# A change to a kernel

A Trainium2 kernel in raw Bass. Each change is traced through the code before it is run; then its result is given, and at the end why.

## The inputs

From the reference program:

~~~python
D_MODEL = 2048
BATCH = 1
SEQ = 512
DEPTH = 1
CTX_LEN = 256
GRID_W = 64
MIX_WIDTH = D_MODEL
A_WIDTH = MIX_WIDTH // 2
A_HEADS = 8
A_HEAD_DIM = A_WIDTH // A_HEADS
A_CHUNK = 128
B_WIDTH = MIX_WIDTH - A_WIDTH
B_HEADS = 8
B_HEAD_DIM = B_WIDTH // B_HEADS
HALF_B = B_HEADS // 2
B_CHUNK = 64
D_FF = 4 * D_MODEL
IN_COLS = 2 * A_WIDTH + 5 * B_WIDTH
EPS = 1e-6
kernel_name = "hybrid_gmlp_hgrn2_dit_layer"
_drawn_inputs = setup_inputs
def setup_inputs(seed: int = 0) -> dict:
    key = jax.random.key(seed)
    ks = jax.random.split(key, 19)
    nrm = jax.random.normal
    d = D_MODEL
    return {
        "x": nrm(ks[0], (BATCH, SEQ, d), jnp.float32),
        "c": nrm(ks[1], (BATCH, d), jnp.float32),
        "ctx": nrm(ks[2], (BATCH, CTX_LEN, d), jnp.float32),
        "c_ctx": nrm(ks[3], (d,), jnp.float32),
        "w_ada": nrm(ks[4], (DEPTH, d, 6 * d), jnp.float32) * d ** -0.5,
        "b_ada": 0.02 * nrm(ks[5], (DEPTH, 6 * d), jnp.float32),
        "norm1_gain": 1.0 + 0.05 * nrm(ks[6], (DEPTH, d), jnp.float32),
        "w_in": nrm(ks[7], (DEPTH, d, IN_COLS), jnp.float32) * d ** -0.5,
        "gmlp_w_s": nrm(ks[8], (DEPTH, A_HEADS, A_CHUNK, A_CHUNK), jnp.float32) * A_CHUNK ** -0.5,
        "gmlp_b_s": 1.0 + 0.05 * nrm(ks[9], (DEPTH, A_HEADS, A_CHUNK), jnp.float32),
        "gmlp_v_gain": 1.0 + 0.05 * nrm(ks[10], (DEPTH, A_HEADS, A_HEAD_DIM), jnp.float32),
        "hgrn_lb_logits": 0.1 * nrm(ks[11], (DEPTH + 1, 2, B_WIDTH), jnp.float32),
        "hgrn_o_gain": 1.0 + 0.05 * nrm(ks[12], (DEPTH, B_HEADS, B_HEAD_DIM), jnp.float32),
        "w_out": nrm(ks[13], (DEPTH, MIX_WIDTH, d), jnp.float32) * MIX_WIDTH ** -0.5,
        "norm2_gain": 1.0 + 0.05 * nrm(ks[14], (DEPTH, d), jnp.float32),
        "w_ff1": nrm(ks[15], (DEPTH, d, D_FF), jnp.float32) * d ** -0.5,
        "w_ff2": nrm(ks[16], (DEPTH, D_FF, d), jnp.float32) * D_FF ** -0.5,
        "final_gain": 1.0 + 0.05 * nrm(ks[17], (d,), jnp.float32),
    }
def setup_inputs(seed=0):
    import zlib
    import numpy as np
    out = dict(_drawn_inputs(seed))
    spreads = {}
    factors = {'ctx': 4.505,
     'c_ctx': 4.182,
     'gmlp_b_s': 3.442,
     'gmlp_v_gain': 3.547,
     'hgrn_lb_logits': 3.096,
     'hgrn_o_gain': 4.019}
    for name, (base, spread) in spreads.items():
        noise = np.random.default_rng([zlib.crc32(name.encode()), seed]).standard_normal(out[name].shape)
        drawn = base * np.exp(spread * noise) if base else spread * noise
        out[name] = __import__('jax').numpy.asarray(drawn.astype(out[name].dtype))
    for name, factor in factors.items():
        out[name] = (out[name] * factor).astype(out[name].dtype)
    return out
~~~

## The kernel

This version passes the check below. Parts that the changes do not touch are left out, as marked.

~~~python
from contextlib import ExitStack
import concourse.bass as bass
from concourse import mybir
F32 = mybir.dt.float32
F32R = mybir.dt.float32r
U8 = mybir.dt.uint8
ACT = mybir.ActivationFunctionType
ALU = mybir.AluOpType
AX = mybir.AxisListType
P = 128
D = 2048
KT = D // P
SEQ, CTX = 512, 256
TT, CT = SEQ // P, CTX // P
HEADS = 8
ROWS, GRID_W = 8, 64
DFF = 8192
BLOCKS = 8
# ... lines 19 to 22 left out
KB = 1024
# ... lines 24 to 30 left out
U_OUT = U_GV + 16
U_MLP = U_OUT + 32
PAIRS = 4 * BLOCKS
U_RING = U_MLP + 8
# ... lines 35 to 41 stand in the diff
CHAIN = ("x", "y", "x", "z", "x", "z", "x")
TARGET = ((0, 0), (0, 0), (1, 0), (1, 1), (1, 1), (1, 0), (0, 1))
FINAL = ((0, 0), (1, 1), (1, 0), (0, 1))
DVE_CUTS = U_CTX_V
CHUNKS = 4
STEP_SLOTS = {0: [0, 1], 2: [2], 3: [3], 4: [4], 5: [5], 6: [6], 7: [7], 8: [8], 10: [9], 12: [10], 15: [11]}
def build(nc, ctx_x, x, w_stream, w_ada, cols, small, masks, bs_row, final_row, ws_t, out):
    with ExitStack() as stack:
# ... lines 50 to 63 left out
        h_hi = fixed("h_hi", [P, KT, SEQ], F32R)
        h_lo = fixed("h_lo", [P, KT, SEQ], F32R)
        x_tok = nc.alloc_sbuf_tensor_at("x_tok", [P, TT, D], F32, offset=r1)
        x_turned = nc.alloc_sbuf_tensor_at("x_turned", [P, KT, SEQ], F32, offset=r1 + 32 * KB)
# ... lines 68 to 83 left out
        def work(name, kb, shape, dt=F32):
            return nc.alloc_sbuf_tensor_at(name, shape, dt, offset=w0 + int(kb * KB))
# ... lines 86 to 102 left out
        prep_tmp = work("prep_tmp", 88, [P, 2, SEQ])
# ... lines 104 to 112 left out
        v_cols = work("v_cols", 0, [P, 2, SEQ])
        mix = work("mix", 0, [P, KT, SEQ])
        q_sb = work("q_sb", 48, [P, SEQ])
        sig = work("sig", 50, [P, 2, SEQ])
        g_sb = work("g_sb", 54, [P, SEQ])
        tot = work("tot", 56, [P, 2, 1024])
        kq = work("kq", 64, [P, 4, SEQ])
        yy = kq[:, 0:2]
        xx = kq[:, 2:4]
        k_meet = work("k_meet", 97, [P, SEQ])
        q_meet = work("q_meet", 95, [P, SEQ])
        ksum = work("ksum", 72, [P, SEQ])
# ... lines 125 to 132 left out
        g_tmp = work("g_tmp", 64, [P, 2, 512])
        x_res = work("x_res", 68, [P, TT, D])
        ws = work("ws", 100, [P, HEADS, P])
        bs = work("bs", 104, [P, HEADS, P])
# ... lines 137 to 144 stand in the diff
        first_hi = work("first_hi", 4, [P, 2, UNIT], F32R)
        first_lo = work("first_lo", 12, [P, 2, UNIT], F32R)
        third_hi = work("third_hi", 84, [P, 2, UNIT], F32R)
        third_lo = work("third_lo", 92, [P, 2, UNIT], F32R)
        comb_r = work("comb", 52, [P, 3, 2, KT // 2, SEQ // 2], F32R)
        comb_raw = [work(f"comb_raw{c}", 60 + 16 * c, [P, KT // 2, SEQ // 2])[:] for c in range(3)]
        comb_s1 = work("comb_s1", 100, [P, KT // 2, SEQ // 2])
# ... lines 152 to 156 left out
        hid_r = work("hid", 52, [P, PRODUCTS, 4, 2, SEQ // 2], F32R)
        hid = hid_r[:].bitcast(F32)
        y = nc.alloc_sbuf_tensor_at("y", [P, TT, D], F32, offset=r1)
        x_mid = nc.alloc_sbuf_tensor_at("x_mid", [P, TT, D], F32, offset=r1 + 32 * KB)
# ... lines 161 to 164 left out
        hid_kept = nc.dram_tensor("hid_kept", [BLOCKS, 4, P, PRODUCTS, SEQ], F32).ap()
        x_kept = nc.dram_tensor("x_kept", [SEQ, D], F32).ap()
# ... lines 167 to 170 left out
        hi_done, lo_done, unit_used = sem("hi_done"), sem("lo_done"), sem("unit_used")
# ... lines 172 to 207 left out
        part_kept, joined, rect, squared = sem("part_kept"), sem("joined"), sem("rect"), sem("squared")
        relu_made, hid_made, half_step, half_hi, half_ready = sem("relu_made"), sem("hid_made"), sem("half_step"), sem("half_hi"), sem("half_ready")
        hid_stored, x_stored, g2_stored = sem("hid_stored"), sem("x_stored"), sem("g2_stored")
        raw2_landed = [sem(f"raw2_landed{i}") for i in range(4)]
        hid_landed = [sem(f"hid_landed{i}") for i in range(PRODUCTS)]
        sum_made, lo2_done, y_added = sem("sum_made"), sem("lo2_done"), sem("y_added")
        rows_landed, gated, x_made, x_scaled, norm_act = sem("rows_landed"), sem("gated"), sem("x_made"), sem("x_scaled"), sem("norm_act")
        last_squared, last_total, last_root, last_rstd = sem("last_squared"), sem("last_total"), sem("last_root"), sem("last_rstd")
# ... lines 216 to 226 left out
        def landed_of(o, g):
            return (raw2_landed[o], 16 * g + 16) if o < 4 else (raw_landed[o - 4], 16 * g + (4 * U_RING + 16))
        def operand_w(par, i):
            slot = (14 * par + i) % 4
            return (w2_hi[:, slot], w2_lo[:, slot]) if slot < 2 else (w_hi[:, slot - 2], w_lo[:, slot - 2])
        def turned_bank(kt):
            return (kt % 4) + (4 if kt // 4 == 1 else 2 if kt // 4 == 3 else 0)
        def first_w(u):
# ... lines 235 to 240 stand in the diff
                return comb_r[:, c, 0, k], comb_r[:, c, 1, k]
            kt, half_of = {0: (k, EARLY), 1: (8 + k, EARLY), 4: (k, LATE), 5: (8 + k, LATE)}[p]
            return h_hi[:, kt, half_of], h_lo[:, kt, half_of]
# ... lines 244 to 248 left out
        def _(sp):
            def load_ada1(n):
# ... lines 251 to 253 left out
                src = w_ada[k * P:(k + 1) * P, 0:4096].rearrange("p (s c) -> p s c", s=2)[:, :, 512 * j:512 * (j + 1)]
                sp.dma_start(ada1_w[:, n % 8], src).then_inc(ada1_landed[n % 8], 16)
# ... lines 256 to 264 left out
            def load_ada2(n, m, dst=ada_w):
                if not (isinstance(n, int) and n == 0 and m < 2):
                    sp.wait_ge(ada_summed, 16 * n + 2 * m - 2)
                src = w_ada[2 * m * P:(2 * m + 2) * P, bass.ds(4096 + 512 * n, 512)]
                sp.dma_start(dst[:, m % 2], src.rearrange("(t p) c -> p t c", p=P)).then_inc(ada_landed[m % 2], 16)
# ... lines 270 to 315 left out
            with sp.Fori(0, 2) as k:
                m = 0
                for u in range(12):
                    load_unit(3 * k + (U_OUT // 4 + 2 + u // 4), u % 4)
                    for _ in range(2 if u % 3 == 2 else 1):
# ... lines 321 to 327 stand in the diff
            def load_hid(b, p):
                src = hid_kept[bass.ds(b, 1), :, :, p].rearrange("a k p c -> p (a k) c")
                sp.dma_start(hid[:, p].rearrange("p k h c -> p k (h c)"), src).then_inc(hid_landed[p], 16)
# ... lines 331 to 340 left out
            def load_operand(g, o):
                landed = raw2_landed[o] if o < 4 else raw_landed[o - 4]
                sp.dma_start(raw_of(o), w_stream[bass.ds(8 * g + (U_RING + o), 1)].rearrange("a p n -> (a p) n")).then_inc(landed, 16)
# ... lines 344 to 353 left out
            for o in (B11, B11 + 1, B22, B22 + 1):
                sp.wait_ge(lo_done, U_RING - 7 + o)
# ... lines 356 to 360 left out
            def f1_loads(g):
# ... lines 362 to 379 left out
                if g == F1_GROUPS - 1:
                    sp.wait_ge(hid_stored, 16 * 4)
                    sp.wait_ge(unit_used, 14 * g + U_RING + 6)
# ... lines 383 to 387 left out
                if g == F1_GROUPS - 1:
                    load_hid(0, 1)
                    sp.wait_ge(unit_used, 14 * g + U_RING + 8)
# ... lines 391 to 394 left out
                    if (g - 1) % 3 == 0:
                        load_ada3(q + 7)
            for g in range(F1_GROUPS):
# ... lines 398 to 404 stand in the diff
            def next_hid(g, b, p):
                sp.wait_ge(unit_used, 14 * g + (U_RING + 2 * p + 2))
                load_hid(b, p)
# ... lines 408 to 413 left out
            group_loads(F1_GROUPS, 1)
            store_pair(PAIRS - 1)
            sp.dma_start(g2_kept.rearrange("(k p) -> p k", p=P), mod2[:, 3], allow_slow_non_contiguous=True).then_inc(g2_stored, 16)
            sp.wait_ge(x_stored, 16 * TT)
            group_loads(F1_GROUPS + 1, 2)
            sp.wait_ge(hid_stored, 16 * PAIRS)
            with sp.Fori(2, BLOCKS - 1) as g:
                group_loads(g + F1_GROUPS, g + 1)
# ... lines 422 to 424 left out
            group_loads(BLOCKS - 1 + F1_GROUPS, 0)
            for t in range(TT):
                sp.dma_start(x_mid[:, t], x_kept[t * P:(t + 1) * P, :]).then_inc(rows_landed, 16)
            with sp.Fori(BLOCKS, F2_GROUPS - 1) as g:
                group_loads(g + F1_GROUPS, g - (BLOCKS - 1))
# ... lines 430 to 434 left out
        def _(pool):
            def lo_unit(q, r):
                pool.wait_ge(hi_done, 4 * q + r + 1)
                pool.tensor_tensor(w_lo[:, r % 2], raw[:, r], w_hi[:, r % 2].bitcast(F32), ALU.subtract).then_inc(lo_done, 1)
# ... lines 439 to 447 left out
            for u in range(6):
                hi, lo = first_w(u)
                pool.wait_ge(hi_done, U_MLP + u + 1)
                pool.tensor_tensor(lo, raw[:, u % 4], hi.bitcast(F32), ALU.subtract).then_inc(lo_done, 1)
# ... lines 452 to 454 left out
        def _(act):
# ... lines 456 to 462 left out
            def hi_unit(q, r, static=False):
                if not (static and q == 0 and r < 2):
                    act.wait_ge(unit_used, 4 * q + r - 1)
                act.wait_ge(raw_landed[r], 16 * q + 16)
                act.activation(w_hi[:, r % 2], raw[:, r], ACT.Copy).then_inc(hi_done, 1)
            def hi_next(u0, q, j):
                hi_unit(q + (u0 // 4 + (j + 2) // 4), (j + 2) % 4)
            def token_out(t):
                for g in (0, 2):
                    act.wait_ge(token_turned, 4 * t + g + 1)
                    act.activation(turned_into(t, g), bank[(4 * t + g) % 6][:].rearrange("p (k c) -> p k c", c=P), ACT.Copy).then_inc(turned_act, 1)
            act.wait_ge(ones_ready, 2)
            for t in range(TT + CT):
# ... lines 476 to 478 left out
                act.activation(junk_in[:], token_tile(t), ACT.Square, accum_out=stat[:, t:t + 1]).then_inc(sumsq, 1)
# ... lines 480 to 593 left out
            for j in range(16):
# ... lines 595 to 597 left out
                if j % 2 == 1:
                    act.wait_ge(unit_used, U_GU + j + 1)
                    act.activation(mix[:, j // 2], bank[(j // 2) % 4][:], ACT.Gelu_apprx_tanh).then_inc(u_read, 1)
            def gate_row_out(g, row):
                for c in range(4):
                    act.wait_ge(row_done, 4 * g + c + 1)
                    act.activation(row[:, c * 512:(c + 1) * 512], bank[4 + c][:], ACT.Copy).then_inc(row_read, 1)
# ... lines 605 to 607 left out
            def gv_out(c, t):
                act.wait_ge(unit_used, U_GV + 8 * c + 8)
# ... lines 610 to 620 left out
            def row_squares(c):
                for t in range(TT):
# ... lines 623 to 627 left out
                    act.activation(sq_junk[:], x_res[:, t, c * 512:(c + 1) * 512], ACT.Square,
                                   accum_out=stat[:, 36 + 4 * t + c:37 + 4 * t + c]).then_inc(part_squared, 1)
            def keep_turned(c):
                for kt in range(4 * c, 4 * c + 4):
                    act.wait_ge(turned, min(kt + 1, 13))
                    act.activation(x_t[:, kt], bank[turned_bank(kt)], ACT.Copy).then_inc(xt_kept, 1)
            def first_hi_unit(u):
                act.wait_ge(raw_landed[u % 4], 16 * (U_MLP // 4 + u // 4) + 16)
                if u < 4:
                    act.wait_ge(unit_used, U_OUT + 6 if u < 2 else U_MLP + u - 3)
                else:
                    act.wait_ge(x_stored, 16 * TT)
                act.activation(first_w(u)[0], raw[:, u % 4], ACT.Copy).then_inc(hi_done, 1)
            def second_hi_unit(u):
                act.wait_ge(raw_landed[u % 4], 16 * (U_MLP // 4 + 1) + 16)
                act.wait_ge(unit_used, U_MLP + u - 3)
                act.activation(w_hi[:, u % 2], raw[:, u % 4], ACT.Copy).then_inc(hi_done, 1)
            def split(i):
# ... lines 646 to 650 left out
                act.activation(h_hi[:, kt], mix[:, kt], ACT.Copy).then_inc(split_hi, 1)
            act.wait_ge(head_out, HEADS)
            act.wait_ge(unit_used, U_OUT)
# ... lines 654 to 680 left out
                act.activation(h_hi[:, kt], x_t[:, kt], ACT.Identity, bias=mod2[:, 1, kt:kt + 1]).then_inc(prep_hi, 1)
                if kt in (2, 3, 11, 13):
                    first_hi_unit({2: 2, 3: 3, 11: 4, 13: 5}[kt])
            act.wait_ge(prep_lo, KT)
# ... lines 685 to 695 stand in the diff
                if i in (0, 1, 2, 3, 12, 13):
                    landed, count = landed_of(o, g)
                    act.wait_ge(landed, count)
                else:
                    act.wait_ge(sum_made, 8 * g + {4: 2, 5: 4, 6: 1, 7: 3, 8: 7, 9: 8, 10: 5, 11: 6}[i])
                act.activation(operand_w(par, i)[0], raw_of(o), ACT.Copy).then_inc(hi_done, 1)
            relu(0, 0, U_MLP + 3, True)
            relu(1, 1, U_MLP + 4, True)
            def comb_round(n, dst, src, made):
                act.wait_ge(comb_made, made)
                act.activation(dst, src, ACT.Copy).then_inc(comb_hi, 8)
            def comb_round_biased(dst, src, bias):
# ... lines 708 to 749 stand in the diff
                if this and i == 12:
                    act.wait_ge(joined, 3 * g + 1)
                    rectify(g, 0, part[2], part[2])
            second_hi_unit(6)
# ... lines 754 to 762 left out
            operand_hi(0, 0, 2)
            relu(3, 3, U_MLP + 8)
            operand_hi(0, 0, 3)
# ... lines 766 to 772 stand in the diff
            for g in range(1, F1_GROUPS + 1):
                for i in range(14):
                    operand_hi(g, g % 2, i)
# ... lines 776 to 782 stand in the diff
                    for i in range(14):
                        operand_hi(2 * k + (F1_GROUPS + n), 1 - n, i)
            def last_squares(k, n):
                i, j = FINAL[k % 4]
                act.wait_ge(x_made, k + 1)
                if k:
# ... lines 789 to 795 stand in the diff
                act.wait_ge(x_scaled, 7 if i else 8)
                act.activation(y[:, t], y[:, t], ACT.Copy, scale=stat[:, 10 + t:11 + t]).then_inc(norm_act, 1)
            def last_sqrt(i):
                act.wait_ge(last_total, 2 - i)
                act.activation(stat[:, 10 + 2 * i:12 + 2 * i], stat[:, 10 + 2 * i:12 + 2 * i], ACT.Sqrt, bias=stat[:, 63:64], scale=1.0 / D).then_inc(last_root, 1)
            for g in range(BLOCKS, F2_GROUPS):
                for i in range(14):
                    operand_hi(g + F1_GROUPS, (g + 1) % 2, i)
# ... lines 804 to 813 left out
        def _(dve):
# ... lines 815 to 819 left out
            dve.tensor_scalar(B1_COL[:, KT:2 * KT], B1_COL[:, KT:2 * KT], 1.0, None, ALU.add).then_inc(b1_ready, 1)
            dve.wait_ge(ident_landed, 16)
            halves = ident[:].rearrange("p (h s r) -> p h s r", h=2, s=2)
            dve.tensor_tensor(pick[:], halves[:, 0, :, 0:2], halves[:, 1, :, 0:2], ALU.add).then_inc(pick_ready, 1)
# ... lines 824 to 827 left out
            for t in range(TT + CT):
# ... lines 829 to 831 left out
                dve.tensor_scalar(token_tile(t), token_tile(t), stat[:, t:t + 1], None, ALU.mult).then_inc(normed, 1)
# ... lines 833 to 835 left out
            def modulation(j):
# ... lines 837 to 844 left out
                dve.tensor_tensor(mod1[:, :, ks], sums, bias, ALU.add).then_inc(mod1_ready, 1)
                dve.wait_ge(mod1_ready, j + 1)
                dve.tensor_tensor(mod1[:, 1, ks], mod1[:, 1, ks], N1_COL[:, ks].unsqueeze(2).to_broadcast([P, 4, 2]), ALU.mult).then_inc(mod1_step, 1)
                dve.wait_ge(mod1_step, j + 1)
            def in_dve(m):
                kt, w = m // 2, m % 2
                src, hi, lo, n = (x_turned, h_hi, h_lo, SEQ) if w == 0 else (c_turned_in, c_hi, c_lo, CTX)
                if m >= 2:
                    dve.wait_ge(in_lo, m - 1)
                dve.tensor_scalar(prep_tmp[:, w, 0:n], src[:, kt], mod1[:, 1, kt, w:w + 1], mod1[:, 0, kt, w:w + 1], ALU.mult, ALU.add).then_inc(in_tmp, 1)
                dve.wait_ge(in_tmp, m + 1)
                dve.wait_ge(in_hi, m + 1)
                dve.tensor_tensor(lo[:, kt], prep_tmp[:, w, 0:n], hi[:, kt].bitcast(F32), ALU.subtract).then_inc(in_lo, 1)
# ... lines 858 to 866 left out
            for i in range(2):
                dve.tensor_tensor(lbt[:, 1 + i], lbl[:, i], lbt[:, 0], ALU.subtract).then_inc(lb_step, 1)
            dve.wait_ge(lb_exp, 1)
            dve.tensor_tensor(lbt[:, 0], lbt[:, 1], lbt[:, 2], ALU.add).then_inc(lb_ready, 1)
# ... lines 871 to 873 left out
            dve.tensor_tensor(lb[:].rearrange("p a b -> p (a b)"), lbt[:, 2], lbt[:, 0], ALU.mult).then_inc(lb_ready, 1)
            dve.wait_ge(lb_ready, 4)
            dve.tensor_scalar(oml[:], lb[:], -1.0, 1.0, ALU.mult, ALU.add).then_inc(lb_ready, 1)
            def cut(h, i):
                dve.wait_ge(hi_done, 4 * h + (U_CTX_HEADS + 2 + i + 1))
                dve.tensor_tensor(w_lo[:, i % 2], raw[:, (2 + i) % 4], w_hi[:, i % 2].bitcast(F32), ALU.subtract).then_inc(lo_done, 1)
            dve.wait_ge(lo_done, DVE_CUTS)
            for i in range(10):
                dve.wait_ge(hi_done, U_CTX_V + i + 1)
                dve.tensor_tensor(w_lo[:, i % 2], raw[:, i % 4], w_hi[:, i % 2].bitcast(F32), ALU.subtract).then_inc(lo_done, 1)
            def c_head_dve(h, first):
                for d in range(2):
# ... lines 886 to 890 left out
                    dve.tensor_scalar(c_f[:, d], c_sig[:, d], oml[:, d, bass.ds(h, 1)], lb[:, d, bass.ds(h, 1)], ALU.mult, ALU.add).then_inc(c_step, 1)
                    dve.wait_ge(c_step, 4 * h + 2 * d + 1)
                    dve.tensor_scalar(c_k[:, d], c_f[:, d], -1.0, 1.0, ALU.mult, ALU.add).then_inc(c_step, 1)
                n = CTX
                dve.tensor_tensor_scan(c_decay[:, 0, n - 2::-1], c_f[:, 0, n - 1:0:-1], c_f[:, 0, 0:n - 1], 1.0, ALU.mult, ALU.bypass).then_inc(c_scan, 1)
# ... lines 896 to 953 left out
            def meet(L):
                for dst, first, step in ((k_meet, 0, 3), (q_meet, 1, 1)):
                    dims = [[4 * SEQ, P], [2 * L, SEQ // (2 * L)], [step * SEQ + L, 2]] + ([[1, L]] if L > 1 else [])
                    src = bass.AP(kq, first * SEQ, dims)
# ... lines 958 to 961 left out
                    ins = dve.tensor_copy(dst, src)
# ... lines 963 to 970 left out
            def grow(h, i):
                L = 1 << (i - 1)
# ... lines 973 to 981 left out
                for a, half in ((xx, 1), (yy, 0)):
                    a = a.rearrange("p d (b two l) -> p d b two l", two=2, l=L)
                    f = t[:, :, :, 1 - half]
                    if L == 1:
                        ins = dve.tensor_tensor(a[:, :, :, half, 0], a[:, :, :, half, 0], f, ALU.mult)
                    else:
                        ins = dve.tensor_tensor(a[:, :, :, half], a[:, :, :, half], f.unsqueeze(3).to_broadcast([P, 2, SEQ // (2 * L), L]), ALU.mult)
# ... lines 989 to 994 left out
            def states(h):
                dve.wait_ge(kv_done, h + 1)
                dve.wait_ge(tot_ready, 7 * h + 7)
                for i in range(3):
                    for d in range(2):
                        c = i if d == 0 else 3 - i
                        before = s_ctx[:, bass.ds(h, 1), d].rearrange("p a v -> p (a v)") if i == 0 else state[:, d, i - 1]
# ... lines 1002 to 1012 left out
            def head_result(h, scanned):
# ... lines 1014 to 1016 left out
                src, g = bank[7][:], g_sb[:]
                if scanned:
                    dst, g = (a.rearrange("p (r c) -> p c r", c=GRID_W) for a in (dst, g))
                    src = src.rearrange("p (c r) -> p c r", r=ROWS)
# ... lines 1021 to 1052 left out
            def gv_squares(c, t0=0, t1=TT):
                for t in range(t0, t1):
# ... lines 1055 to 1058 left out
                    dve.tensor_tensor(g_tmp[:, t % 2], gv[:, c, t], gv[:, c, t], ALU.mult).then_inc(gv_step, 1)
                    dve.wait_ge(gv_step, n + 1)
                    dve.tensor_reduce(rs[:, t], g_tmp[:, t % 2].rearrange("p (h d) -> p h d", d=P), AX.X, ALU.add).then_inc(gv_step, 1)
            def gv_norm(c):
# ... lines 1063 to 1065 left out
                for t in range(TT):
                    v = gv[:, c, t].rearrange("p (h d) -> p h d", d=P)
                    dve.tensor_tensor(v, v, rs[:, t].unsqueeze(2).to_broadcast([P, 4, P]), ALU.mult).then_inc(gv_ready, 1)
            def mixing(c):
                for i in range(4):
# ... lines 1071 to 1076 left out
                    dve.scalar_tensor_tensor(g_tmp[:, i % 2].rearrange("p (n t) -> p n t", t=P), bank[4 * c + i][:].rearrange("p (n t) -> p n t", t=P),
                                             VG_COL[:, h:h + 1], bs[:, h].unsqueeze(1).to_broadcast([P, TT, P]), ALU.mult, ALU.add).then_inc(mixed_step, 1)
                    dve.wait_ge(mixed_step, h + 1)
                    dve.tensor_tensor(mix[:, h], mix[:, h], g_tmp[:, i % 2], ALU.mult).then_inc(mix_a_ready, 1)
# ... lines 1081 to 1085 left out
            def split(i):
                kt = (i + 8) % KT
                dve.wait_ge(split_hi, i + 1)
                dve.tensor_tensor(h_lo[:, kt], mix[:, kt], h_hi[:, kt].bitcast(F32), ALU.subtract).then_inc(split_lo, 1)
# ... lines 1090 to 1103 left out
            def first_residual(c):
                for t in range(TT):
                    n = 4 * c + t
                    dve.wait_ge(out_done, 3 * c + t + 1) if t < 3 else dve.wait_ge(unit_used, U_OUT + 8 * (c + 1))
                    if n >= 2:
                        dve.wait_ge(x_res_ready, n - 1)
                    dve.tensor_tensor(g_tmp[:, n % 2], bank[4 * (c % 2) + t][:], g1_row[:, c * 512:(c + 1) * 512], ALU.mult).then_inc(out_tmp, 1)
                    dve.wait_ge(out_tmp, n + 1)
                    dve.tensor_tensor(x_res[:, t, c * 512:(c + 1) * 512], x_res[:, t, c * 512:(c + 1) * 512], g_tmp[:, n % 2], ALU.add).then_inc(x_res_ready, 1)
# ... lines 1113 to 1128 left out
            dve.tensor_scalar(mod2[:, 2], mod2[:, 2], 1.0, None, ALU.add).then_inc(mod2_step, 1)
            dve.wait_ge(mod2_step, 1)
            dve.tensor_tensor(mod2[:, 2], mod2[:, 2], N2_COL, ALU.mult).then_inc(mod2_step, 1)
            first_residual(3)
            dve.wait_ge(part_squared, 16)
            dve.tensor_reduce(stat[:, 6:10], stat[:, 36:52].rearrange("p (t c) -> p t c", c=4), AX.X, ALU.add).then_inc(total_squared, 1)
            dve.wait_ge(root, TT + CT + 1)
            dve.reciprocal(stat[:, 6:10], stat[:, 6:10]).then_inc(rstd, 1)
            def scale_turned(kt):
                dve.wait_ge(xt_kept, kt + 1)
                dve.scalar_tensor_tensor(x_t[:, kt], x_t[:, kt], mod2[:, 2, kt:kt + 1], bank[6], ALU.mult, ALU.mult).then_inc(scaled, 1)
            dve.wait_ge(rstd_row, 1)
            dve.wait_ge(mod2_step, 2)
            scale_turned(0)
            for kt in range(KT):
                if kt + 1 < KT:
# ... lines 1145 to 1173 stand in the diff
                    return
                if at == 0 and g % 3 == 1 and n > 12:
                    ada2_take(n - 1, 7)
                if n < 16:
                    for i in range(first + at, first + at + (2 if first == 0 and at == 4 else 1)):
                        ada3_part(16 * (n - 12) + i)
            def ada3_part(q):
# ... lines 1181 to 1183 left out
                if i == 0:
                    dve.tensor_scalar(ada_acc3[:], ada_w3[:, q % 2], c, None, ALU.mult).then_inc(ada_summed, 1)
                else:
                    dve.wait_ge(ada_summed, 16 * n + i)
                    dve.scalar_tensor_tensor(ada_acc3[:], ada_w3[:, q % 2], c, ada_acc3[:], ALU.mult, ALU.add).then_inc(ada_summed, 1)
            def f1_chain(par, c):
                return two_banks[{"x": (2, 1)[par], "y": 3, "z": 0}[c]][:, :, 0:SEQ // 2]
            def join(g, n, dst, src):
                dve.wait_ge(part_kept, 3 * g + (1, 3, 2)[n])
                dve.wait_ge(unit_used, 14 * g + (U_RING + (4, 10, 12)[n]))
                dst = dst.rearrange("p (h c) -> p h c", h=2)
                dve.tensor_tensor(dst, src, dst, ALU.add).then_inc(joined, 1)
            def operand_low(g, par, i):
                dve.wait_ge(hi_done, 14 * g + (U_RING + i + 1))
                hi, lo = operand_w(par, i)
                dve.tensor_tensor(lo, raw_of(OPERAND[i // 2] + i % 2), hi.bitcast(F32), ALU.subtract).then_inc(lo2_done, 1)
            def sum_t3(g, h):
# ... lines 1201 to 1203 left out
                dve.tensor_tensor(raw_of(B12 + h), raw_of(B22 + h), raw_of(B12 + h), ALU.subtract).then_inc(sum_made, 1)
            def sum_t2(g, h):
                dve.wait_ge(sum_made, 8 * g + (1 + 2 * h))
                dve.wait_ge(lo2_done, 14 * g + (1 + h))
                dve.tensor_tensor(raw_of(B11 + h), raw_of(B12 + h), raw_of(B11 + h), ALU.add).then_inc(sum_made, 1)
            def sum_t4(g, h):
                dve.wait_ge(sum_made, 8 * g + (2 + 2 * h))
                dve.wait_ge(lo2_done, 14 * g + (3 + h))
                dve.tensor_tensor(raw_of(B21 + h), raw_of(B21 + h), raw_of(B11 + h), ALU.subtract).then_inc(sum_made, 1)
            def sum_t1(g, h):
                dve.wait_ge(sum_made, 8 * g + (5 + h))
                dve.wait_ge(lo2_done, 14 * g + (5 + h))
                dve.tensor_tensor(raw_of(B11 + h), raw_of(B22 + h), raw_of(B11 + h), ALU.subtract).then_inc(sum_made, 1)
            def chain_banks(par, p):
                return two_banks[{"x": (2, 1)[par], "y": 3, "z": 0}[CHAIN[p]]]
            def add_y(g, par, n, p, first=False):
                i, j = TARGET[p]
                dst = tile_pair(y, n, i, j)
                dve.wait_ge(unit_used, 14 * g + (U_RING + 2 * p + 2))
                if first and p in (0, 2, 3, 6):
                    dve.tensor_copy(dst, chain_banks(par, p)[:]).then_inc(y_added, 1)
                else:
                    dve.wait_ge(y_added, 7 * g + (p - 7 * F1_GROUPS))
                    dve.tensor_tensor(dst, chain_banks(par, p)[:], dst, ALU.add).then_inc(y_added, 1)
# ... lines 1228 to 1234 left out
            def f1_dve(g, par):
                operand_low(g, par, 3)
                if g:
                    half_low(2 * g)
                else:
                    half_sums(1)
# ... lines 1241 to 1243 left out
                if g == 0:
                    half_low(1)
                sum_t4(g, 0)
                operand_low(g, par, 5)
                if g == 0:
                    comb_low_biased(24, h_lo[:, lo_rows, LATE], comb_s1[:], h_hi[:, lo_rows, LATE], comb_bias[:])
                ada3_step(g, 1)
                sum_t4(g, 1)
# ... lines 1252 to 1257 stand in the diff
                operand_low(g, par, 8)
# ... lines 1259 to 1272 stand in the diff
                operand_low(g + 1, 1 - par, 0)
                operand_low(g + 1, 1 - par, 1)
                join(g, 2, part[1], f1_chain(par, "z"))
# ... lines 1276 to 1278 left out
                half_sums(2 * g + 2)
                sum_t3(g + 1, 1)
            def group_dve(g, par, n, first=False, after=True, late=None, scaled=None):
                operand_low(g, par, 3)
                if late == PAIRS - 2:
                    half_low(late)
                elif late is not None:
# ... lines 1286 to 1299 stand in the diff
                operand_low(g, par, 8)
                add_y(g, par, n, 2, first)
                operand_low(g, par, 9)
# ... lines 1303 to 1329 left out
            def final_parts(k):
                n, (i, j) = k // 4, FINAL[k % 4]
                row = lambda r: r[:, 1024 * j + 512 * n:1024 * j + 512 * n + 512].unsqueeze(1).to_broadcast([P, 2, 512])
                return tile_pair(y, n, i, j), tile_pair(x_mid, n, i, j), row
            def final_gate(k):
# ... lines 1335 to 1338 left out
                dve.tensor_tensor(yp, yp, row(g2_row), ALU.mult).then_inc(gated, 1)
            def final_add(k):
                yp, xp, row = final_parts(k)
                dve.wait_ge(gated, k + 1)
                dve.tensor_tensor(xp, xp, yp, ALU.add).then_inc(x_made, 1)
            def final_scale(k):
                yp, xp, row = final_parts(k)
                dve.wait_ge(x_made, k + 1)
                dve.tensor_tensor(yp, xp, row(fin_row), ALU.mult).then_inc(x_scaled, 1)
# ... lines 1348 to 1351 left out
            def last_sum(i):
                dve.wait_ge(last_squared, 14 if i else 16)
                dve.tensor_reduce(stat[:, 10 + 2 * i:12 + 2 * i], stat[:, 36 + 8 * i:44 + 8 * i].rearrange("p (t c) -> p t c", c=4), AX.X, ALU.add).then_inc(last_total, 1)
# ... lines 1355 to 1357 left out
            def last_row(i, t):
                dve.wait_ge(last_rstd, 2 - i)
                dve.wait_ge(x_scaled, 7 if i else 8)
                dve.tensor_scalar(y[:, t], y[:, t], stat[:, 10 + t:11 + t], None, ALU.mult).then_inc(norm_dve, 1)
# ... lines 1362 to 1364 left out
            def comb_low(made, dst, src, hi):
                dve.wait_ge(comb_hi, made)
                dve.tensor_tensor(dst, src, hi.bitcast(F32), ALU.subtract).then_inc(comb_ready, 8)
            def comb_low_biased(made, dst, src, hi, bias):
                for k in range(KT // 2):
                    dve.wait_ge(comb_hi, made + k + 1)
                    dve.scalar_tensor_tensor(dst[:, k], src[:, k], bias[:, k:k + 1], hi[:, k].bitcast(F32), ALU.add, ALU.subtract).then_inc(comb_ready, 1)
            dve.tensor_tensor(comb_bias[:], mod2[:, 1, lo_rows], mod2[:, 1, hi_rows], ALU.add).then_inc(comb_bias_made, 1)
            comb_sum(comb_s1[:], x_t[:, lo_rows, LATE], x_t[:, hi_rows, LATE], ALU.add)
            dve.wait_ge(comb_made, 1)
# ... lines 1375 to 1382 stand in the diff
            comb_sum(comb_raw[2], x_t[:, hi_rows, EARLY], comb_raw[0], ALU.subtract)
            half_low(0)
            operand_low(0, 0, 0)
# ... lines 1386 to 1397 stand in the diff
            group_dve(F1_GROUPS + 1, 0, 0, late=PAIRS - 1)
            with dve.Fori(1, 4) as k:
                for i in range(2):
                    group_dve(2 * k + (F1_GROUPS + i), 1 - i, 0)
            for g in range(BLOCKS, F2_GROUPS - 1):
                group_dve(g + F1_GROUPS, (g + 1) % 2, 1, g == BLOCKS, True, None, g - 9 if g - 9 in range(4) else None)
            group_dve(F1_GROUPS + F2_GROUPS - 1, 0, 1, False, False, None, 4)
# ... lines 1405 to 1414 left out
        def _(pe):
# ... lines 1416 to 1447 left out
            def tall(r, half, dst, hi, lo, between=(None, None), rounded=None):
                for k in range(8):
                    if k % 4 == 0 and between[k // 4] is not None:
                        between[k // 4]()
                    kt = 8 * half + k
# ... lines 1453 to 1473 left out
            def in_part(kt, part):
                r, k = kt // 2 % 2, kt % 2
                wh, wl = w_hi[:, r, k * 512:(k + 1) * 512], w_lo[:, r, k * 512:(k + 1) * 512]
                for b in range(3 * part, 3 * part + 3):
# ... lines 1478 to 1648 left out
            def gate_row(g):
                for c in range(4):
                    for i in range(4):
                        k = 4 * c + i
                        src = mod2[:, 3 * g, k:k + 1].to_broadcast([P, P])
# ... lines 1654 to 1847 left out
def kernel(**inputs):
# ... lines 1849 to 1853 left out
    U, V, Q, I, FF, FB, G = (w_in[:, 1024 * i:1024 * (i + 1)] for i in range(7))
# ... lines 1855 to 1872 left out
    for n in range(2):
        for b in range(BLOCKS):
            part = [[wide_units(w2[1024 * b + 512 * i:1024 * b + 512 * (i + 1), 1024 * j + 512 * n:1024 * j + 512 * n + 512])
# ... lines 1876 to 1900 left out
~~~

## The check

Each version is built for the chip and then run in the instruction-level simulator with its race detector on. The run must end, and the outputs must be finite and agree with the reference within bounds. A version can fail by a data race, a semaphore race, a deadlock, NaN or inf, wrong values, a read of memory that it has not written, or a refusal by the build. The simulator fills memory that was never written with NaN and refuses most reads of bytes that still belong to an earlier tile.

## Change 1, to the kernel above

~~~diff
--- before.py
+++ after.py
@@ -35,7 +35,7 @@
 F1_GROUPS = PAIRS // 2 - 1
 F2_GROUPS = 2 * BLOCKS
 UNITS = U_RING + 8 * (F1_GROUPS + F2_GROUPS)
-A21, A11, A12, S2, S3, S1, A22, S4 = range(8)
+A11, A12, S2, S3, S1, A22, S4 = range(7)
 PRODUCTS = 7
 B12, B21, B11, B22 = 0, 2, 4, 6
 OPERAND = (B11, B21, B11, B12, B11, B21, B22)
@@ -137,8 +137,8 @@
         ada_w2 = work("ada_w2", 56, [P, 2, 2, 512])
         ada_acc2 = work("ada_acc2", 0, [P, 512])
         relu_sb = work("relu_sb", 0, [P, 2, SEQ])
-        part = (relu_sb[:, 0], relu_sb[:, 1], work("part2", 106, [P, SEQ])[:])
-        half_r = work("half", 4, [P, 8, 2, SEQ // 2], F32R)
+        part = (relu_sb[:, 0], relu_sb[:, 1], work("part2", 106, [P, SEQ])[:], work("part3", 18, [P, SEQ])[:])
+        half_r = work("half", 4, [P, PRODUCTS, 2, SEQ // 2], F32R)
         half = half_r[:].bitcast(F32)
         sq_junk = work("sq_junk", 2, [P, 512])
         x_t = work("x_t", 20, [P, KT, SEQ])
@@ -235,6 +235,11 @@
             hi, lo = ((first_hi, first_lo), (w_hi, w_lo), (third_hi, third_lo))[u // 2]
             return hi[:, u % 2], lo[:, u % 2]
         EARLY, LATE = slice(0, SEQ // 2), slice(SEQ // 2, SEQ)
+        def quarters(m):
+            if m < 2:
+                return relu_sb[:, 0, EARLY], relu_sb[:, 1, EARLY], relu_sb[:, 0, LATE], relu_sb[:, 1, LATE]
+            early, late = (part[2], part[1]) if m % 2 == 0 else (part[3], part[0])
+            return early[:, EARLY], early[:, LATE], late[:, EARLY], late[:, LATE]
         def tokens_of(p, k):
             if p in (2, 3, 6):
                 c = (2, 3, 6).index(p)
@@ -321,7 +326,7 @@
                         load_ada2(2 * k + (8 + m // 8), m % 8, ada_w2)
                         m += 1
             hid_rows = hid_kept.rearrange("b k p o c -> (b k) p (o c)")
-            half_rows = half[:, 1:8].rearrange("p o h c -> p (o h c)")
+            half_rows = half.rearrange("p o h c -> p (o h c)")
             def store_pair(m):
                 sp.wait_ge(half_ready, m + 1)
                 sp.dma_start(hid_rows[bass.ds(m, 1)].rearrange("a p c -> (a p) c"), half_rows).then_inc(hid_stored, 16)
@@ -398,7 +403,6 @@
                 f1_loads(g)
             store_pair(PAIRS - 2)
             sp.wait_ge(unit_used, 14 * F1_GROUPS + U_RING)
-            sp.wait_ge(squared, 4 * F1_GROUPS - 2)
             sp.wait_ge(mod2_made, 16)
             for p in range(4, 7):
                 load_hid(0, p)
@@ -685,11 +689,19 @@
             def relu(i, w, used, first=False):
                 act.wait_ge(unit_used, used)
                 if not first:
-                    act.wait_ge(hid_made, i - 1)
+                    act.wait_ge(half_ready, 1)
                 act.activation(relu_sb[:, w % 2], bank[w], ACT.Relu).then_inc(relu_made, 1)
             def half_split(m):
+                a11, a12, a21, a22 = quarters(m)
                 act.wait_ge(half_step, 4 * m + 4)
-                act.activation(half_r[:, 1:8, 0], half[:, 1:8, 1], ACT.Copy).then_inc(half_hi, 1)
+                if m < 2:
+                    act.activation(half_r[:, A11, 0], a11, ACT.Copy)
+                    act.activation(half_r[:, A12, 0], a12, ACT.Copy)
+                else:
+                    act.activation(half_r[:, A11:A12 + 1, 0], (part[2] if m % 2 == 0 else part[3]).rearrange("p (h c) -> p h c", h=2), ACT.Copy)
+                act.activation(half_r[:, S2:S1 + 1, 0], half[:, S2:S1 + 1, 1], ACT.Copy)
+                act.activation(half_r[:, A22, 0], a22, ACT.Copy)
+                act.activation(half_r[:, S4, 0], half[:, S4, 1], ACT.Copy).then_inc(half_hi, 1)
             def operand_hi(g, par, i):
                 act.wait_ge(unit_used, 14 * g + (U_RING + i - 3))
                 o = OPERAND[i // 2] + i % 2
@@ -708,42 +720,35 @@
                 for k in range(KT // 2):
                     act.activation(dst[:, k], src[:, k], ACT.Identity, bias=bias[:, k:k + 1]).then_inc(comb_hi, 1)
             def keep_part(g, n, dst, src):
-                if g:
-                    act.wait_ge(squared, 4 * g - (3, 0, 0)[n])
+                act.wait_ge(half_ready, max(2, 2 * g + (1, 1, 2)[n]))
                 act.wait_ge(unit_used, 14 * g + (U_RING + (2, 6, 8)[n]))
                 act.activation(dst.rearrange("p (h c) -> p h c", h=2), src, ACT.Copy).then_inc(part_kept, 1)
             def rectify(g, n, src, dst):
                 act.activation(dst, src, ACT.Relu).then_inc(rect, 1)
-            def half_square(g, n, src):
                 act.wait_ge(rect, 4 * g + n + 1)
-                act.wait_ge(hid_stored, 16 * (2 * g + 2 + n // 2))
-                dst = half[:, A11:A12 + 1, 1] if n in (0, 3) else half[:, A21:A22 + 1:A22 - A21, 1]
-                act.activation(dst, src.rearrange("p (h c) -> p h c", h=2), ACT.Square).then_inc(squared, 1)
+                act.activation(dst, dst, ACT.Square).then_inc(squared, 1)
             def f1_chain(par, c):
                 return two_banks[{"x": (2, 1)[par], "y": 3, "z": 0}[c]][:, :, 0:SEQ // 2]
             def after_hi(g, par, i, before, this):
+                if before and i == 1:
+                    act.wait_ge(joined, 3 * g - 1)
+                    rectify(g - 1, 1, part[0], part[0])
                 if before and i == 2:
                     act.wait_ge(joined, 3 * g)
-                    rectify(g - 1, 1, part[1], part[1])
-                    half_square(g - 1, 0, part[2])
-                    half_square(g - 1, 1, part[1])
+                    rectify(g - 1, 2, part[1], part[1])
                 if before and i == 3:
                     half_split(2 * g)
+                if before and i == 4:
+                    act.wait_ge(half_ready, 2 * g)
+                    act.wait_ge(unit_used, 14 * g + U_RING)
+                    rectify(g - 1, 3, f1_chain(1 - par, "x"), part[3].rearrange("p (h c) -> p h c", h=2))
                 if this and i == 5:
                     if g == 0:
                         act.wait_ge(comb_ready, 24)
                     keep_part(g, 0, part[2], f1_chain(par, "x"))
-                if before and i == 6:
-                    rectify(g - 1, 2, part[0], part[0])
-                    act.wait_ge(squared, 4 * g - 2)
-                    act.wait_ge(unit_used, 14 * g + U_RING)
-                    act.activation(part[1].rearrange("p (h c) -> p h c", h=2), f1_chain(1 - par, "x"), ACT.Relu).then_inc(rect, 1)
-                if before and i == (9 if this else 13):
-                    half_square(g - 1, 2, part[0])
-                    half_square(g - 1, 3, part[1])
                 if this and i == 9:
                     keep_part(g, 1, part[1], f1_chain(par, "x"))
-                if before and this and i == 11:
+                if before and this and i == 9:
                     half_split(2 * g + 1)
                 if this and i == 11:
                     keep_part(g, 2, part[0], f1_chain(par, "z"))
@@ -766,7 +771,6 @@
             act.wait_ge(comb_bias_made, 1)
             comb_round_biased(h_hi[:, 0:KT // 2, LATE], comb_s1[:], comb_bias[:])
             half_split(1)
-            act.wait_ge(hid_made, 4)
             for i in range(4, 14):
                 operand_hi(0, 0, i)
                 after_hi(0, 0, i, False, True)
@@ -776,7 +780,7 @@
                     after_hi(g, g % 2, i, True, g < F1_GROUPS)
             for i in range(14):
                 operand_hi(F1_GROUPS + 1, 0, i)
-                if i == 4:
+                if i == 5:
                     half_split(PAIRS - 1)
             with act.Fori(1, 4) as k:
                 for n in range(2):
@@ -789,7 +793,7 @@
                     act.wait_ge(last_squared, 2 * k)
                 for t in (2 * i, 2 * i + 1):
                     c = 2 * j + n
-                    act.activation(half[:, 6 + t % 2].rearrange("p h c -> p (h c)"), x_mid[:, t, c * 512:(c + 1) * 512], ACT.Square,
+                    act.activation(part[3] if t % 2 else half[:, 6].rearrange("p h c -> p (h c)"), x_mid[:, t, c * 512:(c + 1) * 512], ACT.Square,
                                    accum_out=stat[:, 36 + 4 * t + c:37 + 4 * t + c]).then_inc(last_squared, 1)
             def last_row(i, t):
                 act.wait_ge(last_rstd, 2 - i)
@@ -1145,29 +1149,36 @@
                     scale_turned(kt + 1)
                 dve.wait_ge(prep_hi, kt + 1)
                 dve.scalar_tensor_tensor(h_lo[:, kt], x_t[:, kt], mod2[:, 1, kt:kt + 1], h_hi[:, kt].bitcast(F32), ALU.add, ALU.subtract).then_inc(prep_lo, 1)
-            def square(i, w, m):
+            def square(i, w):
                 dve.wait_ge(relu_made, i + 1)
-                if w == 0 and not (isinstance(m, int) and m == 0):
-                    dve.wait_ge(hid_stored, 16 * m)
-                r = relu_sb[:, w].rearrange("p (h c) -> p h c", h=2)
-                for o, h in ((A11, 0), (A21, 1)) if w == 0 else ((A12, 0), (A22, 1)):
-                    ins = dve.tensor_tensor(half[:, o, 1], r[:, h], r[:, h], ALU.mult)
-                ins.then_inc(hid_made, 1)
+                dve.tensor_tensor(relu_sb[:, w], relu_sb[:, w], relu_sb[:, w], ALU.mult).then_inc(hid_made, 1)
             def half_sums(m):
+                a11, a12, a21, a22 = quarters(m)
                 f = half[:, :, 1]
                 if m < 2:
                     dve.wait_ge(hid_made, 2 * m + 2)
                 else:
-                    dve.wait_ge(squared, 2 * m - 2)
-                dve.tensor_tensor(f[:, S1], f[:, A21], f[:, A22], ALU.add).then_inc(half_step, 1)
-                dve.tensor_tensor(f[:, S3], f[:, A11], f[:, A21], ALU.subtract).then_inc(half_step, 1)
+                    dve.wait_ge(squared, 2 * m - 1 if m % 2 == 0 else 2 * m - 2)
+                if m:
+                    dve.wait_ge(hid_stored, 16 * m)
+                dve.tensor_tensor(f[:, S1], a21, a22, ALU.add).then_inc(half_step, 1)
+                dve.tensor_tensor(f[:, S3], a11, a21, ALU.subtract).then_inc(half_step, 1)
                 dve.wait_ge(half_step, 4 * m + 1)
-                dve.tensor_tensor(f[:, S2], f[:, S1], f[:, A11], ALU.subtract).then_inc(half_step, 1)
+                dve.tensor_tensor(f[:, S2], f[:, S1], a11, ALU.subtract).then_inc(half_step, 1)
                 dve.wait_ge(half_step, 4 * m + 3)
-                dve.tensor_tensor(f[:, S4], f[:, A12], f[:, S2], ALU.subtract).then_inc(half_step, 1)
+                dve.tensor_tensor(f[:, S4], a12, f[:, S2], ALU.subtract).then_inc(half_step, 1)
             def half_low(m):
+                a11, a12, a21, a22 = quarters(m)
                 dve.wait_ge(half_hi, m + 1)
-                dve.tensor_tensor(half_r[:, 1:8, 1], half[:, 1:8, 1], half[:, 1:8, 0], ALU.subtract).then_inc(half_ready, 1)
+                if m < 2:
+                    dve.tensor_tensor(half_r[:, A11, 1], a11, half[:, A11, 0], ALU.subtract)
+                    dve.tensor_tensor(half_r[:, A12, 1], a12, half[:, A12, 0], ALU.subtract)
+                else:
+                    dve.tensor_tensor(half_r[:, A11:A12 + 1, 1], (part[2] if m % 2 == 0 else part[3]).rearrange("p (h c) -> p h c", h=2),
+                                      half[:, A11:A12 + 1, 0], ALU.subtract)
+                dve.tensor_tensor(half_r[:, S2:S1 + 1, 1], half[:, S2:S1 + 1, 1], half[:, S2:S1 + 1, 0], ALU.subtract)
+                dve.tensor_tensor(half_r[:, A22, 1], a22, half[:, A22, 0], ALU.subtract)
+                dve.tensor_tensor(half_r[:, S4, 1], half[:, S4, 1], half[:, S4, 0], ALU.subtract).then_inc(half_ready, 1)
             def ada3_step(g, at):
                 n, first = 12 + (g - 1) // 3, (0, 6, 11)[(g - 1) % 3]
                 if g == 0:
@@ -1252,6 +1263,8 @@
                 sum_t1(g, 0)
                 operand_low(g, par, 6)
                 operand_low(g, par, 7)
+                if g:
+                    half_sums(2 * g + 1)
                 sum_t1(g, 1)
                 join(g, 0, part[2], f1_chain(par, "y"))
                 ada3_step(g, 2)
@@ -1259,14 +1272,12 @@
                 if g == 0:
                     comb_low(24, comb_r[:, 2, 1], comb_raw[2], comb_r[:, 2, 0])
                 operand_low(g, par, 9)
+                if g:
+                    half_low(2 * g + 1)
                 operand_low(g, par, 10)
-                if g:
-                    half_sums(2 * g + 1)
                 ada3_step(g, 3)
                 operand_low(g, par, 11)
                 operand_low(g, par, 12)
-                if g:
-                    half_low(2 * g + 1)
                 operand_low(g, par, 13)
                 join(g, 1, part[0], f1_chain(par, "x"))
                 ada3_step(g, 4)
@@ -1286,14 +1297,14 @@
                     half_sums(late)
                 sum_t2(g, 1)
                 operand_low(g, par, 4)
-                if late == PAIRS - 1:
-                    half_low(late)
                 sum_t4(g, 0)
                 add_y(g, par, n, 0, first)
                 operand_low(g, par, 5)
                 sum_t4(g, 1)
                 sum_t1(g, 0)
                 operand_low(g, par, 6)
+                if late == PAIRS - 1:
+                    half_low(late)
                 add_y(g, par, n, 1, first)
                 operand_low(g, par, 7)
                 sum_t1(g, 1)
@@ -1375,8 +1386,8 @@
             comb_sum(comb_raw[0], comb_s1[:], x_t[:, lo_rows, EARLY], ALU.subtract)
             dve.wait_ge(x_stored, 16 * TT)
             comb_sum(comb_raw[1], x_t[:, lo_rows, EARLY], x_t[:, lo_rows, LATE], ALU.subtract)
-            square(0, 0, 0)
-            square(1, 1, 0)
+            square(0, 0)
+            square(1, 1)
             half_sums(0)
             dve.wait_ge(comb_made, 3)
             dve.wait_ge(unit_used, U_MLP + 6)
@@ -1386,12 +1397,12 @@
             operand_low(0, 0, 1)
             comb_low(8, comb_r[:, 1, 1], comb_raw[1], comb_r[:, 1, 0])
             comb_low_biased(8, comb_r[:, 0, 1], comb_raw[0], comb_r[:, 0, 0], mod2[:, 1, hi_rows])
-            square(2, 0, 1)
+            square(2, 0)
             sum_t3(0, 0)
             sum_t2(0, 0)
             operand_low(0, 0, 2)
             sum_t3(0, 1)
-            square(3, 1, 1)
+            square(3, 1)
             for g in range(F1_GROUPS):
                 f1_dve(g, g % 2)
             group_dve(F1_GROUPS, 1, 0, True, True, PAIRS - 2)
~~~

### Trace

1. The diff, in order.
- Constants: `A21` goes, so the seven stored operands are indices 0 to 6.
- `part` gains `part3` at 18 KB; `half_r` shrinks from 8 to 7 slots.
- `quarters(m)` names where a11, a12, a21, a22 live.
- `half_rows` covers all of `half`.
- SP loses `squared` 4*F1_GROUPS-2.
- ACT: `relu` and `keep_part` wait on `half_ready`. `half_split` is split up. `rectify` squares in place and `half_square` goes. `after_hi` is rescheduled, `hid_made` 4 is dropped, `half_split(PAIRS-1)` moves to i==5, and `last_squares` uses `part[3]` as junk.
- DVE: `square` works in place. `half_sums` has new waits. `half_low` is split. `half_sums(2g+1)`, `half_low(2g+1)` and the late `half_low` move.

2. Space. `half_r` is 7*2*256*4 = 14336 bytes, 4 to 18 KB; `part3` is 2 KB, 18 to 20; `x_t` starts at 20. The old `half` ended at 20 KB, so the total footprint is unchanged. `first_lo` (from 12 KB) was already under the old `half`. `part[3]` is first written in group 1 after `unit_used` 14+U_RING, past the MLP units that read `first_lo`. Closed.

3. Layout. The old slots 1..7 were A11, A12, S2, S3, S1, A22, S4; the new 0..6 have the same order. `half_rows` is 7*2*256 = 3584 values, as `(o c)` = 7*512. Same DRAM image.

4. Does `quarters` hold the same values? For m<2 the old code put relu row 0 into A11/A21 and row 1 into A12/A22; the new tuple agrees. For even m the old code put `part[2]` into A11,A12 and `part[1]` into A21,A22; agrees. For odd m, the x-chain (formerly in `part[1]`, now in `part[3]`) feeds A11,A12 and `part[0]` feeds A21,A22; agrees. A21 is not stored, only used in S1 and S3.

5. `rect`/`squared` counts. Group g gives n=0 at its own i==12, then n=1,2,3 at i==1,2,4 of g+1, each incrementing both semaphores, with the self-wait `rect` 4g+n+1 between Relu and Square. `half_sums(2g+2)` needs n=0 and n=2: 4g+3 = 2m-1. `half_sums(2g+1)` needs n=3 of group g-1: 4g = 2m-2. For m=2, 3; m=3, 4; m=31, 60 = 4*14+4. Correct.

6. Joins. `join` n=0,1,2 goes to `part[2]`, `part[0]`, `part[1]`. At i==1 the wait 3g-1 = 3(g-1)+2 covers `part[0]`; at i==2, 3g covers `part[1]`. DVE issues `join(g-1,1)` before `operand_low(g,0)` and `join(g-1,2)` after `operand_low(g,1)`, whose high half ACT issues before its i==1 wait. No cycle.

7. Are the parts overwritten while still read? `keep_part` n=0 and n=1 wait `half_ready` 2g+1, hence `half_low(2g)`, the last reader of `part[2]` and `part[1]`; ACT's own reads come before `half_hi`. n=2 waits 2g+2, hence `half_low(2g+1)`, the last reader of `part[0]`. In group 0 the max gives 2, so both initial pairs are done. `part[3]` is rewritten at i==4 after `half_ready` 2g, i.e. `half_low(2g-1)`. Closed.

8. Can ACT and DVE block each other in a middle group, g=5? DVE: low 3, `half_low(10)` (ACT split(10) at i==3), low 4, 5, 6, 7, `half_sums(11)` (`squared` 20, ACT at i==4). ACT i==4 needs `half_ready` 10, from the previous group, and `unit_used` 70+U_RING. ACT i==5 needs `half_ready` 11, already reached. ACT i==9 keeps n=1, then split(11) needs `half_step` 48 from the sums just made. DVE then does low 8, low 9, `half_low(11)`; ACT i==11 needs `half_ready` 12. `operand_hi` 8 needs `sum_made` 7 (`sum_t1(g,0)`, before the sums); 9 needs 8, and `sum_t1(g,1)` follows the sums without needing ACT 9. No cycle between these two.

9. Do the DMA waits block? `half_sums(m)` waits `hid_stored` 16*m. For even m the old chain reached the same wait through ACT's i==2 squares before the same DVE point. For m=1 the old `square(2,0,1)` waited earlier. For odd m from 3 to 29, DVE now waits after low 7; formerly ACT waited at i==9. `store_pair(2g)` needs `half_ready` 2g+1, set at low 3. Its position in `f1_loads` is left out. The printed last-group waits, `unit_used` +6 and +8, need units 0 to 7 only, which DVE has supplied by then. Nothing printed closes a cycle; a residual doubt remains.

10. Is `half` overwritten during a store? `half_sums(m)` writes after 16*m, and ACT's split follows through `half_step`. Only one store is in flight, because store m+1 needs `half_ready` m+2, so a wait at a multiple of 16 cannot be met by a mixture, the hazard the Trainium skill describes under "Why a DMA increments its semaphore by 16 and not by 1".

11. Start-up. `relu(2)` and `relu(3)` overwrite `relu_sb`; `half_ready` 1 means `half_low(0)`, after ACT's split(0), has read it. The place of `half_split(0)` relative to `relu(2)` is left out. On DVE `half_low(0)` precedes `operand_low(0,0,0)`, and `square(2,0)` follows several later steps. `half_split(1)` waits `half_step` 8, which implies `hid_made` 4, so the dropped ACT wait is covered. `square` in place is followed by `hid_made` 2 or 4 before the sums, so the DVE read-after-write has a semaphore, as the Trainium skill's VectorE page requires.

12. Only the last instruction of `half_split` and `half_low` increments. The pieces write disjoint slots and do not read one another. The Trainium skill's PSUM page calls the ScalarE and VectorE queues strict FIFO; that page speaks of issue, but `grow` also takes one increment after several writes. In `half_sums` each dependent step keeps its `half_step` wait.

13. The removed SP wait. `hid` slot 6 spans 100 to 108 KB and covers `part[2]` at 106. The last readers are now split(30) and `half_low(30)`. `store_pair(PAIRS - 2)`, just before on SP, waits `half_ready` 31, exactly that `half_low`. The load is ordered.

14. Tail. Group 16 on DVE: low 3, `half_sums(31)` (`squared` 60, `hid_stored` 496), `sum_t2`, low 4, low 5, low 6, `half_low(31)`. ACT: hi 5, split(31) on `half_step` 128, hi 6. Low 5 needs only hi 5 and low 6 needs hi 6 after the split; the split needs only the earlier sums. `store_pair(30)` is issued before the group 15 loads. Closed.

15. PSUM bank of the x chain: Relu n=3 reads it after `unit_used` 14g+U_RING, now at i==4 instead of i==6, still the fourth `rect` of its group. Any PE wait on a full group's `rect` keeps its meaning; those PE lines are left out.

16. `last_squares`: `half[:, 6]` is 16 to 18 KB and `part[3]` 18 to 20, both 512 wide, written after `x_made`, long past pair 31. Operand shapes elsewhere agree on both sides, at matching start partitions.

17. Weighing: no certain fault. The riskiest new access is the SP load of `hid` slot 6 over `part[2]`, closed by `sp.wait_ge(half_ready, m + 1)` in `store_pair`. The remaining doubt is a deadlock through the unprinted order of `f1_loads` or of `half_split(0)`. The forecast is a pass.

Verdict before the run: it passes the check (chance of passing: 80 in 100).

### Result

The version passed the check. It also gave the right result on a Trainium2 chip.

## Why change 1 passed

A near version failed with a data race:

~~~text
RaceCondition: Single-core race (core 0)
READ(fin_row_138) without proper synchronization with prior op WRITE(half_117) which is Activation instruction #1153, but this READ is only synchronized with Activation instructions through #1152.
Prior Instruction I-4668 : ACT Activation wait:S[last_squared]>=2 out=[dt.float32@half_117_set+2048:[[3584, 128], [1, 512]], dt.float32@stat_68_set+46:[[64, 128], [1, 1]]] in=[dt.float32@x_mid_136_set+5120:[[8192, 128], [1, 512]], 0, 1, 0] func=ActivationFunctionType.Square  update:S[last_squared]++1
[cut]
~~~

From that version to this one:

~~~diff
--- before.py
+++ after.py
@@ -794,5 +794,5 @@
                 for t in (2 * i, 2 * i + 1):
                     c = 2 * j + n
-                    act.activation(half[:, 4 + t % 2].rearrange("p h c -> p (h c)"), x_mid[:, t, c * 512:(c + 1) * 512], ACT.Square,
+                    act.activation(part[3] if t % 2 else half[:, 6].rearrange("p h c -> p (h c)"), x_mid[:, t, c * 512:(c + 1) * 512], ACT.Square,
                                    accum_out=stat[:, 36 + 4 * t + c:37 + 4 * t + c]).then_inc(last_squared, 1)
             def last_row(i, t):
~~~

The change moves `half` from eight slots to seven, so `half` covers 4 to 18 KB and `part3` takes 18 to 20 KB. The place most easily broken is the junk output of `last_squares`, because its slot index is tied to the old layout: `half[:, 6 + t % 2]` would now index slot 7, which no longer exists.

The near version used `half[:, 4 + t % 2]`. Its message shows the Square writing 512 floats of `half_117` at `+2048`, counted in elements of a 3584-element row: 2048 is 4 slots of 512 floats, so the write is slot 4, at 12 to 14 KB. The later read is of `fin_row_138`, ordered only through Activation #1152 while the write is #1153. So slot 4 of `half` shares bytes with `fin_row`, which DVE reads in `final_scale`; the junk write there overlaps a live row.

The line that keeps this version right is `act.activation(part[3] if t % 2 else half[:, 6]...`. Slot 6 is at 16 to 18 KB and `part[3]` at 18 to 20 KB, the same 4 KB that old slots 6 and 7 occupied. The placement of `fin_row` is left out, so its extent beyond this overlap is not shown. The rule, that an unordered read and write of the same bytes race, comes from the message.

The trace in hindsight. The forecast was right. Step 16 treats the line in which the near version differs: it placed `half[:, 6]` at 16 to 18 KB and `part[3]` at 18 to 20, but did not note that these are the old junk bytes or that `fin_row` may lie beside them; it closed on "written after `x_made`, long past pair 31", which orders the write against `half` but says nothing of a neighbouring tensor. Step 2 holds although `UNIT`, and so the end of `first_lo`, is left out: the first write of `part[3]` waits for `unit_used` 14+U_RING, past the units that read `first_lo`. The result settles the deadlock doubts of steps 9, 11 and 17, which rested on left-out lines, and step 15's unseen PE waits. Step 12's single increment per group is also borne out.

To carry over. When a buffer loses a slot, find every other use of its slots, scratch outputs included, and check in bytes which neighbouring tensors the re-indexed slot now shares.
